# A change to a kernel

A Trainium2 kernel in Tile. Each change is traced through the code before it is run; then its result is given, and at the end why.

## The inputs

From the reference program:

~~~python
D_MODEL = 1024
BATCH = 1
SEQ = 1024
DEPTH = 1
PLE_DIM = 256
NORM_EPS = 1e-6
SSD_HEADS = 8
SSD_HEAD_DIM = 64
SSD_WIDTH = SSD_HEADS * SSD_HEAD_DIM
SSD_GROUPS = 2
SSD_STATE = 128
SSD_CONV = 4
SSD_CHUNK = 128
SSD_CONV_CH = SSD_WIDTH + 2 * SSD_GROUPS * SSD_STATE
DIFF_HEADS = 4
DIFF_QK_DIM = 32
DIFF_V_DIM = 2 * DIFF_QK_DIM
DIFF_QK_WIDTH = DIFF_HEADS * 2 * DIFF_QK_DIM
DIFF_WIDTH = DIFF_HEADS * DIFF_V_DIM
Q_BLOCK = 128
REL_BUCKETS = 32
REL_MAX_DIST = 128
MLSTM_HEADS = 4
MLSTM_HEAD_DIM = 64
MLSTM_WIDTH = MLSTM_HEADS * MLSTM_HEAD_DIM
MLSTM_CHUNK = 128
MIX_WIDTH = SSD_WIDTH + DIFF_WIDTH + MLSTM_WIDTH
FFN_HIDDEN = 256 * (-(-(8 * D_MODEL) // (3 * 256)))
IN_SPLITS = (SSD_WIDTH, SSD_CONV_CH, SSD_HEADS,
             DIFF_QK_WIDTH, DIFF_QK_WIDTH, DIFF_WIDTH,
             MLSTM_WIDTH, MLSTM_WIDTH, MLSTM_WIDTH, MLSTM_WIDTH, MLSTM_HEADS, MLSTM_HEADS)
IN_COLS = sum(IN_SPLITS)
kernel_name = "hybrid_ssd_diffattn_mlstm_trunk"
~~~

The reference program's inputs, by name, type and shape:

~~~text
x: float32 [1, 1024, 1024]
p: float32 [1, 1, 1024, 256]
norm1_w: float32 [1, 1024]
w_in: float32 [1, 1024, 3344]
ssd_conv_w: float32 [1, 4, 1024]
ssd_conv_b: float32 [1, 1024]
ssd_dt_bias: float32 [1, 8]
ssd_a_log: float32 [1, 8]
ssd_d: float32 [1, 8]
ssd_norm_w: float32 [1, 512]
diff_lq1: float32 [1, 32]
diff_lk1: float32 [1, 32]
diff_lq2: float32 [1, 32]
diff_lk2: float32 [1, 32]
diff_norm_w: float32 [1, 64]
rel_bias: float32 [32, 4]
mlstm_i_bias: float32 [1, 4]
mlstm_f_bias: float32 [1, 4]
mlstm_norm_w: float32 [1, 256]
w_out: float32 [1, 1024, 1024]
norm2_w: float32 [1, 1024]
w_ffn_gate: float32 [1, 1024, 2816]
w_ffn_up: float32 [1, 1024, 2816]
w_ffn_down: float32 [1, 2816, 1024]
ple_gate_w: float32 [1, 1024, 1024]
ple_proj_w: float32 [1, 256, 1024]
final_norm_w: float32 [1024]
~~~

## The kernel

This version passes the check below. Parts that the changes do not touch are left out, as marked.

~~~python
import math
from contextlib import ExitStack, contextmanager
import numpy as np
import concourse.bass as bass
import concourse.tile as tile
from concourse import mybir
from concourse.masks import make_identity
from concourse._compat import with_exitstack
F32 = mybir.dt.float32
F32R = mybir.dt.float32r
AF = mybir.ActivationFunctionType
ALU = mybir.AluOpType
AX = mybir.AxisListType
PSUM = bass.MemoryType.PSUM
DRAM = bass.MemoryType.DRAM
P = 128
S = 1024
D = 1024
NT = S // P
KT = D // P
H2 = 512
EPS = 1e-6
FF = 2816
NF = FF // P
FGROUPS = [2] * 11
C_Z, C_XBC, C_DT, C_DQ, C_DK, C_DV = 0, 512, 1536, 1544, 1800, 2056
C_MQ, C_MK, C_MV, C_MO, C_MI = 2312, 2568, 2824, 3080, 3336
SMALL = 99
def layout(i):
# ... lines 30 to 38 left out
    tiles = [w[:, c:c + P] for c in c0]
# ... lines 40 to 42 left out
    gu = np.stack([np.asarray(i["w_ffn_gate"])[0], np.asarray(i["w_ffn_up"])[0]])
# ... lines 44 to 47 left out
    def col(v, n):
        return np.asarray(v).reshape(n, P).T
    def row(v):
        return np.broadcast_to(np.asarray(v).reshape(1, -1), (P, np.asarray(v).size))
    cwt = np.asarray(i["ssd_conv_w"])[0].reshape(4, 8, P).transpose(2, 1, 0).reshape(P, 32)
    dsk = np.asarray(i["ssd_d"])[0].reshape(4, 2).T
    o["small"] = np.concatenate([
        cwt, col(i["ssd_conv_b"], 8), col(i["ssd_norm_w"], 4), col(i["mlstm_norm_w"], 2),
        np.tile(np.asarray(i["diff_norm_w"])[0], 2)[:, None], np.repeat(dsk, 64, axis=0),
# ... lines 57 to 68 left out
class InOrder:
    def __init__(self, tc, pe):
        self.tc, self.pe, self.last = tc, pe, None
    def _behind(self, ins):
        if self.last is not None:
            self.tc.add_manual_dep(ins.ins, self.last.name, mybir.DependencyInfo(
                mybir.DependencyClass.NoSync, mybir.DependencyReason.DATA), reason="program order")
        self.last = ins.ins
        return ins
    def matmul(self, *args, **kw):
        return self._behind(self.pe.matmul(*args, **kw))
    def transpose(self, *args, **kw):
        return self._behind(self.pe.transpose(*args, **kw))
@with_exitstack
def trunk(ctx: ExitStack, tc: tile.TileContext, a, out):
# ... lines 84 to 86 left out
    const = ctx.enter_context(tc.tile_pool(name="const", bufs=1))
    raw = ctx.enter_context(tc.tile_pool(name="raw", bufs=1))
    stream = ctx.enter_context(tc.tile_pool(name="stream", bufs=2))
    gp = ctx.enter_context(tc.tile_pool(name="gp", bufs=4))
    ymp = ctx.enter_context(tc.tile_pool(name="ymp", bufs=2))
    dram = ctx.enter_context(tc.tile_pool(name="dram", bufs=1, space=DRAM))
    def right(name, bufs=1):
        return tc.alloc_tile_pool(name=name, bufs=bufs, side="right", reuse_waits="tile")
    def left(name, bufs=1):
        return tc.alloc_tile_pool(name=name, bufs=bufs, side="left", reuse_waits="tile")
    def psum(name, bufs):
        return tc.alloc_tile_pool(name=name, bufs=bufs, space=PSUM, reuse_waits="tile")
    ident = const.tile([P, P], F32, name="ident")
    make_identity(nc, ident)
    ones = const.tile([P, P], F32, name="ones")
    pool.memset(ones, 1.0)
    tri = const.tile([P, P], F32, name="tri")
    pool.affine_select(tri, ones, pattern=[[1, P]], compare_op=ALU.is_ge, fill=0.0, base=0, channel_multiplier=-1)
    mhalf = const.tile([P, 16], F32, name="mhalf")
    pool.memset(mhalf, -0.5)
    def split(src, hi, lo, eng):
        act.copy(hi, src)
        eng.tensor_tensor(lo, src, hi.bitcast(F32), ALU.subtract)
    def load_split(src, hi, lo, eng, pl=None, bufs=1):
        r_ = (pl or raw).tile([P] + list(hi.shape)[1:], F32, tag="raw", name="raw", bufs=bufs)
        sync.dma_start(r_, src)
        split(r_, hi, lo, eng)
    def mm3_steps(ps, pairs):
        n = len(pairs)
        for i, (lh, ll, rh, rl) in enumerate(pairs):
            pe.matmul(ps, lh, rh, start=(i == 0), stop=False)
            pe.matmul(ps, lh, rl, start=False, stop=False)
            pe.matmul(ps, ll, rh, start=False, stop=(i == n - 1))
            yield
    def mm3(ps, pairs):
        for _ in mm3_steps(ps, pairs):
            pass
    up = left("up", 4)
    def parts(half, name):
        return [[up.tile([P, 4, H2], F32R, tag="AB"[half], name=f"{name}{half}{i}{j}") for j in range(2)]
                for i in range(2)]
    uT = [parts(half, "uT") for half in range(2)]
    def uh(half, k):
        return uT[half][0][k // 4][:, k % 4, :]
    def ul(half, k):
        return uT[half][1][k // 4][:, k % 4, :]
    pj = psum("pj", 2)
    zp = right("zp", 1)
    p1pre = right("p1pre", 1)
    dv = p1pre.tile([P, NT, 256], F32, name="dv")
    p0 = right("p0", 1)
    arena = ymp.tile([P, 4 * H2], F32, tag="ym", name="arena")
    used = [0]
    def carve(parts_, *shape):
        n = math.prod(shape)
        v = arena[0:parts_, used[0]:used[0] + n]
        used[0] += n
        return v if len(shape) == 1 else v.rearrange(
            "p (a b) -> p a b", b=shape[1]) if len(shape) == 2 else v.rearrange(
            "p (a b c) -> p a b c", b=shape[1], c=shape[2])
    gt = carve(P, NT, 16)
    ps0 = psum("ps0", 2)
    GW = 272
    wdvh = p0.tile([P, KT, GW], F32R, name="wdvh")
    wdvl = p0.tile([P, KT, GW], F32R, name="wdvl")
    sm = const.tile([P, SMALL], F32, name="sm")
    lq = p0.tile([P, P], F32, name="lq")
    buckets = p0.tile([32, 388], F32, name="buckets")
# ... lines 155 to 164 left out
    n2w = sm[:, 75:83]
    n1w = sm[:, 83:91]
    fnw = sm[:, 91:99]
    def rstd(ps, n, width, pl, eps=None):
        ms = pl.tile([P, width], F32, tag=f"ms{width}", name="ms", bufs=1)
        if eps is None:
            dve.tensor_scalar(ms, ps, 1.0 / n, EPS, ALU.mult, ALU.add)
        else:
            dve.scalar_tensor_tensor(ms, ps, 1.0 / n, eps, ALU.mult, ALU.add)
        rs = pl.tile([P, width], F32, tag=f"rs{width}", name="rs", bufs=1)
        pool.tensor_tensor(rs, ms, mhalf[:, :width], ALU.pow)
        return rs
    def token_rstd(sq, ps, n, pl):
        nt = sq.shape[-1] // P
        for t in range(nt):
            pe.matmul(ps[:, t:t + 1], sq[:, t * P:(t + 1) * P], ones[:, 0:1], start=True, stop=True)
        return rstd(ps[:, 0:nt], n, nt, pl)
    def spread(rs, pb):
        for t in range(rs.shape[-1]):
            pe.transpose(pb[:, t * P:(t + 1) * P], rs[:, t:t + 1].to_broadcast([P, P]), ident)
    @contextmanager
    def late(n):
        tc.cur_priority += n
        yield
        tc.cur_priority -= n
    def w_tile():
        return stream.tile([P, 2, KT, P], F32R, tag="st8", name="w")
    def split_w(src, w):
        for k in range(0, KT, 2):
            split(src[:, k:k + 2], w[:, 0, k:k + 2], w[:, 1, k:k + 2], pool)
    def load_w(src):
        w = w_tile()
        r_ = raw.tile([P, KT, P], F32, tag="raw", name="raw")
        sync.dma_start(r_, src)
        split_w(r_, w)
        return w
    KS = ((5, 6), (4, 5))
    XQ = 4
    xt = [[gp.tile([P, 4, H2], F32, tag="g8", name="xt") for _ in range(2)] for _ in range(2)]
    def x_tokens(t0, n):
        half, c = t0 // H2, slice(t0 % H2, t0 % H2 + n)
        return [xt[half][k // 4][:, k % 4, c] for k in range(KT)]
    def load_x(t0, n):
        half, m = t0 // H2, H2 // n
        for k in range(0, KT, m):
            sync.dma_start(xt[half][k // 4][:, k % 4:k % 4 + m, t0 % H2:t0 % H2 + n],
                           x[k * P:(k + m) * P, t0:t0 + n].rearrange("(i p) s -> p i s", p=P))
    def x_squares(t0, n):
        v = x_tokens(t0, n)
        ssq = p0.tile([P, n], F32, tag="ssq", name="ssq", bufs=2)
        act.activation(ssq, v[0], AF.Square)
        for k in range(1, KT):
            sq = p0.tile([P, n], F32, tag="sq", name="sq", bufs=4)
            act.activation(sq, v[k], AF.Square)
            dve.tensor_tensor(ssq, ssq, sq, ALU.add)
        return token_rstd(ssq, ps0.tile([P, 4], F32, tag="st", name="st", bufs=1), D, p0)
    def norm1(t0, n, rs):
        half, c = t0 // H2, slice(t0 % H2, t0 % H2 + n)
        pb = ps0.tile([P, n], F32, tag="rb", name="rb", bufs=1)
        spread(rs, pb)
        for k, v in enumerate(x_tokens(t0, n)):
            un = p0.tile([P, n], F32, tag="un", name="un", bufs=3)
            dve.scalar_tensor_tensor(un, v, n1w[:, k:k + 1], pb, ALU.mult, ALU.mult)
            split(un, uh(half, k)[:, c], ul(half, k)[:, c], dve)
    warm = p0.tile([P, 1], F32, name="warm")
# ... lines 230 to 232 left out
    wqk = ymp.tile([P, 2, KT, P], F32, tag="ym", name="wqk")
    wdv = []
    for kk in range(0, KT, 2):
# ... lines 236 to 238 left out
        w_ = p0.tile([P, 2, GW], F32, tag="wdv", name="wdv", bufs=4)
# ... lines 240 to 244 left out
    skew = dram.tile([4, P * 384], F32, name="skew")
    rows = dram.tile([4, 384], F32, name="rows")
    def bias_rows():
        pb = pj.tile([4, 384], F32, tag="pj", name="pb")
        pe.matmul(pb, rb, oh, start=True, stop=True)
        bs = p0.tile([4, 384], F32, name="bs")
        act.copy(bs, pb)
        sync.dma_start(rows, bs)
        sync.dma_start(skew.rearrange("h (p u) -> p h u", u=384), rows[None].to_broadcast([P, 4, 384]))
# ... lines 254 to 262 left out
    q_d = [dram.tile([P, 4, S], F32, name=f"q_d{i}") for i in range(2)]
    k_d = [dram.tile([P, 4, S], F32, name=f"k_d{i}") for i in range(2)]
    def qk_evac(dst, parts_, scale):
        def evac(ps, half):
            c = slice(half * H2, (half + 1) * H2)
            t_ = gp.tile([P, 4, H2], F32, tag="g8", name="qk")
            act.activation(t_[:, 0, :], ps, AF.Copy, scale=scale)
            dve.tensor_copy(t_[:, 1, :].bitcast(F32R), t_[:, 0, :])
            dve.tensor_tensor(t_[:, 2, :], t_[:, 0, :], t_[:, 1, :], ALU.subtract)
            for r, part in enumerate(parts_):
                sync.dma_start(dst[r * 32:(r + 1) * 32, :, c].rearrange("d m s -> (d m) s"), t_[:, 1 + part, :])
        return evac
    def q_evac(hp):
        return qk_evac(q_d[hp], (0, 0, 1, 1), -(32.0 ** -0.5))
    def k_evac(hp):
        return qk_evac(k_d[hp], (0, 1, 0, 1), 1.0)
    def proj_pairs(w, half):
        return [(w[:, 0, k, :], w[:, 1, k, :], uh(half, k), ul(half, k)) for k in range(KT)]
    def dv_steps(half, t, name):
        c = slice(t * P, (t + 1) * P)
        ps = ps0.tile([P, GW], F32, tag="pd", name=name, bufs=4)
        return ps, mm3_steps(ps, [(uh(half, k)[:, c], ul(half, k)[:, c], wdvh[:, k, :], wdvl[:, k, :])
                                  for k in range(KT)])
    def dv_evac(half, t, ps):
        act.copy(dv[:, 4 * half + t, :], ps[:, 0:256])
        dve.tensor_copy(gt[:, 4 * half + t, :], ps[:, 256:272])
    pq, pk = (pj.tile([P, H2], F32, tag="pj", name=n) for n in ("pq", "pk"))
    pds = []
    for t0 in (0, 256):
# ... lines 292 to 295 left out
            ps, st = dv_steps(0, t, "pd")
# ... lines 297 to 310 left out
    pq, pk = (pj.tile([P, H2], F32, tag="pj", name=n) for n in ("pq", "pk"))
    for _ in zip(mm3_steps(pq, proj_pairs(wq, 1)), mm3_steps(pk, proj_pairs(wk, 1))):
# ... lines 313 to 316 left out
        ps, st = dv_steps(1, t, "pd")
        for _ in st:
# ... lines 319 to 325 left out
    SCB = 3
    psa = psum("psa", 2)
    def projections():
        n, w = 0, None
        while True:
# ... lines 331 to 333 left out
            else:
                w = w or load_w(a["w_tiles"][i])
                nxt = None
                for half in range(2):
                    ps = pj.tile([P, H2], F32, tag="pj", name="pj")
# ... lines 339 to 349 left out
    def next_w(n):
        for i, _ in jobs[n + 1:]:
            if i is not None:
                return load_w(a["w_tiles"][i])
        return None
# ... lines 355 to 357 left out
    def fill(us):
        owed[0] += us
        while owed[0] > 0 and done[0] < len(jobs):
            step()
    def step():
        if not running:
            running.append(projections())
        owed[0] -= next(running[0])
    def finish(n):
        while done[0] < n:
            step()
        owed[0] = 0.0
        if rest[0]:
            rest[0]()
            rest[0] = None
    G = (4.0, 2.5, 3.0, 3.0, 2.5)
    nacs = const.tile([P, NT, 8], F32, name="nacs")
    dtv = const.tile([P, NT, 8], F32, name="dtv")
    dst = const.tile([P, NT, 8], F32, name="dst")
    cdec = const.tile([P, NT, 8], F32, name="cdec")
    rg = const.tile([P, NT, 4], F32, name="rg")
    es = const.tile([P, NT, 4], F32, name="es")
    em = const.tile([P, NT, 4], F32, name="em")
    nlam = const.tile([P, 1], F32, name="nlam")
    acs_d = dram.tile([64, P], F32, name="acs_d")
    nmx_d = dram.tile([32, P], F32, name="nmx_d")
    wi_d = dram.tile([32, P], F32, name="wi_d")
# ... lines 385 to 407 left out
    pcs = psa.tile([P, 2, NT, 12], F32, tag="pt", bufs=6 - SCB, name="pcs")
# ... lines 409 to 411 left out
    cs = carve(P, 2, NT, 12)
# ... lines 413 to 421 left out
    ptr = psa.tile([P, 2, P], F32, tag="pt", bufs=6 - SCB, name="ptr")
# ... lines 423 to 432 left out
    psm = psa.tile([P, 4, 64], F32, tag="pt", bufs=6 - SCB, name="psm")
# ... lines 434 to 469 left out
    LATE = 600
    AHEAD = 3
    AW = 5
    L1, L2, L3 = 200, 0, -100
    R, F = (34, 42), (2.5, 0.8, 8.0)
    SF, ME, MF = (1.9, 1.9), 0.6, (2.2, 2.2, 2.2)
    bcg, xg = [], []
    def conv_job(i, dst_, j, d):
        prev = [None]
        def evac(ps, half):
            st = p1.tile([P, 3 + H2], F32, tag="cst", name="cst", bufs=2)
# ... lines 481 to 486 left out
            if not dst_:
                dst_.extend(gp.tile([P, 4, H2], F32, tag="g8", name="conv") for _ in range(2))
# ... lines 489 to 494 left out
    ym = [ymp.tile([P, 4, H2], F32, tag="ym", name=f"ym{i}") for i in range(2)]
    last_exp = [None]
    asum = const.tile([P, 2, 16], F32, name="asum")
    def attention(hp):
        tb = p1.tile([P, 1280], F32, tag="tb", name="tb", bufs=2)
        pool.memset(tb[:, 256:1024], 0.0)
        for hl, o in ((0, 1024), (1, 0)):
# ... lines 502 to 506 left out
        def load_keys(i):
            ks[i] = p1.tile([P, 4, H2], F32R, tag="ks", name="ks", bufs=2)
            pool.dma_start(ks[i], k_d[hp][:, :, i * H2:(i + 1) * H2])
        for qb in (range(NT - 1, -1, -1) if hp == 0 else range(NT)):
# ... lines 511 to 514 left out
            q_ = p1.tile([P, 4, P], F32R, tag="qs", name="qs", bufs=2)
            pool.dma_start(q_, q_d[hp][:, :, qb * P:(qb + 1) * P])
            def col(hl, b, qb=qb):
                return b if hl == 0 or qb == 0 else (b - (qb - 1)) % (qb + 1)
            def runs(hl):
                o = []
                for b in range(qb + 1):
                    if o and col(hl, b) == o[-1][2] + o[-1][1] and col(hl, b) % 4 and b % 4:
                        o[-1][1] += 1
                    else:
                        o.append([b, 1, col(hl, b)])
                return o
# ... lines 527 to 529 left out
    def head(hp, qb, hl, q_, ks, tb, col, runs, pv):
# ... lines 531 to 533 left out
        nm = p1.tile([P, 4], F32, tag="nm", name="nm", bufs=6)
        rs0 = asum[:, qb // 4, 4 * (qb % 4) + 2 * hp + hl:4 * (qb % 4) + 2 * hp + hl + 1]
        rs = p1.tile([P, 1], F32, tag="rs", name="rs", bufs=6)
        t_ = tb[:, 1280 - kl:1280] if hl == 0 else tb[:, 0:kl] if qb else tb[:, P:2 * P]
        for m in range(2):
            hm = 2 * hl + m
            if qb >= 4:
                em_ = p1.tile([P, S], F32, tag=f"e{m}", name="e", bufs=3 - m)
            elif m == 0:
                em_ = p1.tile([P, S], F32, tag=f"e{hl}", name="e", bufs=3 - hl)
# ... lines 544 to 546 left out
            for c0 in range(0, qb + 1, 4):
                ps = psa.tile([P, H2], F32, tag="sc", name="sc", bufs=SCB)
# ... lines 549 to 562 left out
        with late(L2):
            rr_ = p1.tile([P, 1], F32, tag="rr", name="rr", bufs=6)
# ... lines 565 to 568 left out
        for b0 in range(0, qb + 1, 4):
            n = min(4, qb + 1 - b0)
            tp = psa.tile([P, 4, P], F32, tag="pt", bufs=6 - SCB, name="tp")
# ... lines 572 to 574 left out
            t_ = zp.tile([P, 4, P], F32, tag="t2", name="aT", bufs=3)
# ... lines 576 to 578 left out
            if hl == 0 and b0 == 0:
                pv[0] = psa.tile([P, P], F32, tag="pt", bufs=6 - SCB, name="pv")
# ... lines 581 to 588 left out
        order = [(hp, qb) for hp in range(2) for qb in (range(NT - 1, -1, -1) if hp == 0 else range(NT))
                 for _ in range(2)]
        rate = [R[hp] / (4 * sum(qb + AW for qb in range(NT))) for hp in range(2)]
        src = (head_ for hp in range(2) for head_ in attention(hp))
# ... lines 593 to 623 left out
    mq = [p2.tile([P, 2, H2], F32, name=f"mq{i}") for i in range(2)]
    mk = [p2.tile([P, 2, H2], F32, name=f"mk{i}") for i in range(2)]
    v1 = p2.tile([P, NT, 4, 65], F32, name="v1")
    pool.memset(v1[:, :, :, 64:65], 1.0)
    def mx(shape, name):
        return psx.tile([P] + shape, F32, tag="mx", name=name)
    p2a = right("p2a", 1)
    def copy_job(i, dst_, j, scale):
        def evac(ps, half):
            act.activation(dst_[half][:, j, :], ps, AF.Copy, scale=scale)
        return i, evac
    def v_job(i, j):
        def evac(ps, half):
            st = zp.tile([P, H2], F32, tag="t2", name="vst", bufs=3)
            act.copy(st, ps)
            def by_token():
                tp = mx([4, P], "vtp")
                for b in range(4):
                    pe.transpose(tp[:, b, :], st[:, b * P:(b + 1) * P], ident)
                dve.tensor_copy(v1[:, 4 * half:4 * half + 4, 2 * j:2 * j + 2, 0:64],
                                tp.rearrange("p b (h e) -> p b h e", h=2))
            return by_token
        return i, evac
    state = [None, None]
    cst = [p2.tile([P, 4, 65], F32, name=f"cst{i}") for i in range(2)]
    for i in range(2):
        pool.memset(cst[i], 0.0)
    def ssd_chunk(c, g):
        half, cc = c // 4, slice((c % 4) * P, (c % 4 + 1) * P)
# ... lines 653 to 656 left out
        ar = p2a.tile([P, 4, P], F32, tag="ar", name="ar", bufs=3)
        sync.dma_start(ar, acs_d[c * 8 + 4 * g:c * 8 + 4 * g + 4, :].rearrange("(o h) l -> o h l", o=1)
                       .to_broadcast([P, 4, P]))
        dm = p2a.tile([P, 4, P], F32, tag="dm", name="dm", bufs=3)
# ... lines 661 to 665 left out
        cbm = p2a.tile([P, P], F32, tag="cbm", name="cbm", bufs=2)
# ... lines 667 to 671 left out
        xdt = p2a.tile([P, 4, 64], F32, tag="xdt", name="xdt", bufs=3)
# ... lines 673 to 676 left out
        if c < NT - 1:
            pb_ = mx([P], "pb_")
            pe.transpose(pb_, bT, ident)
            bn = p2a.tile([P, P], F32, tag="bn", name="bn", bufs=2)
            act.copy(bn, pb_)
            xds = p2a.tile([P, 4, 64], F32, tag="xds", name="xds", bufs=2)
            dve.tensor_tensor(xds, xdt, dst[:, c, hs, None].to_broadcast([P, 4, 64]), ALU.mult)
        yield
        py = mx([2, P], "py")
# ... lines 686 to 693 left out
        if c < NT - 1:
            pst = mx([4, 64], "pst")
            pe.matmul(pst, bn, xds, start=True, stop=True)
            new = p2a.tile([P, 4, 64], F32, tag="prev", name="prev", bufs=4)
# ... lines 698 to 707 left out
        yield
    def pipeline(units, lag, fills):
        units = list(units)
        n = len(units)
        for u in range(n + lag * (len(fills) - 1)):
            for i, us in enumerate(fills):
                if 0 <= u - lag * i < n:
                    next(units[u - lag * i])
                    fill(us)
    def mlstm_chunk(c):
        half, cc = c // 4, slice((c % 4) * P, (c % 4 + 1) * P)
        qT = mq[half][:, :, cc]
        kT = mk[half][:, :, cc]
        w = p2.tile([P, 4, P], F32, tag="w", name="w", bufs=2)
# ... lines 722 to 724 left out
        wi = p2.tile([P, 2, P], F32, tag="wi", name="wi", bufs=2)
# ... lines 726 to 740 left out
        if c > 0:
            qw = p2.tile([P, 2, P], F32, tag="qw", name="qw", bufs=2)
            pool.tensor_tensor(qw, qT, wi, ALU.mult)
        if c < NT - 1:
            ke = p2.tile([P, 4, 64], F32, tag="ke", name="ke", bufs=2)
# ... lines 746 to 769 left out
        den = p2.tile([P, 4], F32, tag="den", name="den", bufs=2)
# ... lines 771 to 774 left out
        ht = p2.tile([P, 4, 64], F32, tag="ht", name="ht", bufs=2)
        dve.tensor_tensor(ht, pn[:, :, 0:64], den[:, :, None].to_broadcast([P, 4, 64]), ALU.mult)
        sq = p2.tile([P, 4, 64], F32, tag="hsq", name="hsq", bufs=1)
        dve.tensor_tensor(sq, ht, ht, ALU.mult)
        ss = p2.tile([P, 4], F32, tag="hss", name="hss", bufs=2)
# ... lines 780 to 800 left out
    sel = const.tile([P, 2], F32, name="sel")
# ... lines 802 to 804 left out
    dnw8 = const.tile([P, 1], F32, name="dnw8")
    dve.tensor_scalar(dnw8, dnw, 1.0 - (0.8 - 0.6 * math.exp(0.0)), None, ALU.mult)
    def z_job(j):
        def evac(ps, half):
            zt = t2("zt")
            act.activation(zt, ps, AF.Tanh, scale=0.5)
            dve.scalar_tensor_tensor(zt, zt, 1.0, ps, ALU.add, ALU.mult)
            y = xg[half][:, j, :]
            dve.scalar_tensor_tensor(y, zt, 0.5, y, ALU.mult, ALU.mult)
        return 18 + j, evac
    og = {}
    def o_job(j):
        def evac(ps, half):
            og[half, j] = t2("og", "og", 4)
            act.activation(og[half, j], ps, AF.Tanh, scale=0.5)
            dve.tensor_scalar(og[half, j], og[half, j], 0.5, 0.5, ALU.mult, ALU.add)
            if j == 1:
                with late(LATE * half):
                    o_gate(half)
                    split_y(half, ym[half], 1)
        return 22 + j, evac
    def o_gate(half):
        for j in range(2):
            y = ym[half][:, 2 + j, :]
            dve.tensor_tensor(y, y, og[half, j], ALU.mult)
    def ms_tile():
        return psn.tile([P, H2], F32, tag="ms", name="ms", bufs=1)
    def attention_norm(half):
        ps = ms_tile()
        for j in range(2):
            sq = zp.tile([P, H2], F32, tag="t2", name="sq", bufs=3)
# ... lines 836 to 841 left out
        for j in range(2):
            rx = zp.tile([P, 4, 2, 64], F32, tag="t2", name="rx", bufs=3)
# ... lines 844 to 862 left out
        pb = mx([H2], "pb") if half == 0 else ms_tile()
# ... lines 864 to 867 left out
    yT = [None, None]
    def split_y(half, src, i):
        if yT[half] is None:
            yT[half] = parts(half, "yT")
        for j in range(4):
            split(src[:, j, :], yT[half][0][i][:, j, :], yT[half][1][i][:, j, :], dve)
    ht_ = [[None, None], [None, None]]
    free8 = [(gp, "g8"), (gp, "g8"), (gp, "g8"), (ymp, "ym")]
    def load_h(half, jj):
        pl_, tg_ = free8[2 * half + jj]
        ht_[half][jj] = pl_.tile([P, 4, H2], F32, tag=tg_, name=f"h{half}{jj}")
        sync.dma_start(ht_[half][jj], x[jj * H2:(jj + 1) * H2, half * H2:(half + 1) * H2]
                       .rearrange("(i p) s -> p i s", p=P))
    p2c = right("p2c", 1)
    def t2(name, tag="t2", bufs=4):
        return p2c.tile([P, H2], F32, tag=tag, name=name, bufs=bufs)
    for jj in range(2):
        load_h(0, jj)
    sn = [ssd_norm(half) for half in range(2)]
    def ssd_norm_job(half):
        return None, lambda: next(sn[half])
    def y_job(half):
        def ready():
            with late(LATE * half):
                next(sn[half])
                split_y(half, xg[half], 0)
        return None, ready
# ... lines 895 to 913 left out
    for j in range(8):
        if j in (0, 7):
            w_ = stream.tile([P, 2, KT, P], F32R, tag="st8", name="wo")
            load_split(a["w_out"][j], w_[:, 0], w_[:, 1], dve)
        else:
            r_ = p3.tile([P, KT, P], F32, tag="raw", name="raw", bufs=3)
            sync.dma_start(r_, a["w_out"][j])
            w_ = p3.tile([P, 2, KT, P], F32R, name=f"wo{j}")
            split(r_, w_[:, 0], w_[:, 1], dve)
        wo.append(w_)
    pso = psum("pso", 1)
    u2T = [None, None]
    def h(half, j):
        return ht_[half][j // 4][:, j % 4, :]
    sq2 = {}
    def norm2(half, stat, wide):
        rs = token_rstd(sq2[half], stat(), D, const)
        yield
        pb = wide()
        spread(rs, pb)
        u2T[half] = parts(half, "u2T")
        for k in range(8):
            un = zp.tile([P, H2], F32, tag="t2", name="un", bufs=3)
            dve.scalar_tensor_tensor(un, h(half, k), n2w[:, k:k + 1], pb, ALU.mult, ALU.mult)
            split(un, u2T[half][0][k // 4][:, k % 4, :], u2T[half][1][k // 4][:, k % 4, :], dve)
        yield
    for half in range(2):
        if half == 1:
# ... lines 942 to 944 left out
            n2 = norm2(0, ms_tile, lambda: pso.tile([P, H2], F32, tag="rb2", name="rb2", bufs=1))
        order = (0, 7, 1, 2, 3, 4, 5, 6)
        for j in order:
            ps = pso.tile([P, H2], F32, tag="po", name="po", bufs=3)
# ... lines 949 to 951 left out
            if j == order[0]:
                ssq = zp.tile([P, H2], F32, tag="ssq", name="ssq", bufs=1)
                act.activation(ssq, h(half, j), AF.Square)
            else:
                sq = zp.tile([P, H2], F32, tag="t2", name="sq", bufs=3)
                act.activation(sq, h(half, j), AF.Square)
                pool.tensor_tensor(ssq, ssq, sq, ALU.add)
            if half == 1 and j in order[0:2]:
                next(n2)
        sq2[half] = ssq
    pso.release()
    psn.release()
    p3.release()
    pj.release()
    p4 = right("p4", 1)
    psf = psum("psf", 1)
    def u4(name):
        return p4.tile([P, S], F32R, tag="u4", name=name, bufs=12)
    f0 = 0
    for gsz in FGROUPS:
        fs = range(f0, f0 + gsz)
        f0 += gsz
        hid, wd, wgu = [], [], []
        for f in fs:
            if f % 2 == 0:
                gu, guh = (stream.tile([P, 2, KT, P], F32R, tag="st8", name="gu") for _ in range(2))
            else:
                gu = gp.tile([P, 2, KT, P], F32R, tag="g8", name="gu")
                guh = ymp.tile([P, 2, KT, P], F32R, tag="ym", name="guh")
            rp = (raw, 1) if f == 0 else (p4, 3)
            load_split(a["w_gu"][f, :, 0], guh[:, 0], gu[:, 0], dve, *rp)
            load_split(a["w_gu"][f, :, 1], guh[:, 1], gu[:, 1], dve if f == 0 else pool, *rp)
            wgu.append((guh, gu))
        for f in fs:
            wl, wh = u4("wl"), u4("wh")
            load_split(a["w_down"][f * P:(f + 1) * P, :], wh, wl, pool, p4, 3)
            wd.append((wh, wl))
            hid.append((u4("hh"), u4("hl")))
        for half in range(2):
            cs = slice(half * H2, (half + 1) * H2)
            for f, (guh, gu), (hh, hl) in zip(fs, wgu, hid):
                pg = psf.tile([P, H2], F32, tag="pg", name="pg", bufs=2)
                pu = psf.tile([P, H2], F32, tag="pu", name="pu", bufs=2)
                for g, ps in ((0, pg), (1, pu)):
                    mm3(ps, [(guh[:, g, k, :], gu[:, g, k, :], u2T[half][0][k // 4][:, k % 4, :],
                              u2T[half][1][k // 4][:, k % 4, :]) for k in range(KT)])
                    if f == 0 and half == 0:
                        if g == 0:
                            wide = lambda: psf.tile([P, H2], F32, tag="pd", name="rb2", bufs=4)
                            n2 = norm2(1, wide, wide)
                        next(n2)
                sl = zp.tile([P, H2], F32, tag="t2", name="sl", bufs=3)
                act.activation(sl, pg, AF.Silu)
                dve.tensor_tensor(sl, sl, pu, ALU.mult)
                split(sl, hh[:, cs], hl[:, cs], dve)
        if f0 == NF:
            pr0 = raw.tile([P, 2, H2], F32, tag="raw", name="pr", bufs=1)
            sync.dma_start(pr0, p[:, 0:H2].rearrange("(i p) s -> p i s", p=P))
            wph, wpl = (stream.tile([P, 2, D], F32R, tag="st8", name=nm) for nm in ("wph", "wpl"))
            for k in range(2):
                load_split(a["ple_proj_w"][k * P:(k + 1) * P, :], wph[:, k], wpl[:, k], dve, p4, 3)
            pp0 = ymp.tile([P, 2, 2, H2], F32R, tag="ym", name="pp0")
            ph_ = {0: (pp0[:, 0], pp0[:, 1])}
            split(pr0, *ph_[0], dve)
            wg = [gp.tile([P, 2, KT, P], F32R, tag="g8", name="wg")]
            load_split(a["ple_gate_w"][0], wg[0][:, 0], wg[0][:, 1], dve, p4, 3)
        for half in range(2):
            cs = slice(half * H2, (half + 1) * H2)
            for j in range(8):
                js = slice(j * P, (j + 1) * P)
                pd = psf.tile([P, H2], F32, tag="pd", name="pd", bufs=4)
                mm3(pd, [(wh[:, js], wl[:, js], hh[:, cs], hl[:, cs]) for (hh, hl), (wh, wl) in zip(hid, wd)])
                dve.tensor_tensor(h(half, j), h(half, j), pd, ALU.add)
    psf.release()
    p4.release()
    p5 = right("p5", 1)
    pse = psum("pse", 1)
    def load_p(t0, n):
        pr = raw.tile([P, 2, n], F32, tag="raw", name="pr", bufs=1)
        sync.dma_start(pr, p[:, t0:t0 + n].rearrange("(i p) s -> p i s", p=P))
        return pr
    def split_p(t0, n, pr):
        pp_ = ymp.tile([P, 2, 2, n], F32R, tag="ym", name="pp_")
        ph_[t0] = (pp_[:, 0], pp_[:, 1])
        split(pr, *ph_[t0], dve)
    for j in range(1, 8):
        r_ = (raw if j % 2 else p5).tile([P, KT, P], F32, tag="raw", name="raw", bufs=1)
        sync.dma_start(r_, a["ple_gate_w"][j])
        wg.append(p5.tile([P, 2, KT, P], F32R, name=f"wg{j}"))
        split(r_, wg[j][:, 0], wg[j][:, 1], dve)
    hT = [None, None]
    for half in range(2):
        hT[half] = parts(half, "hT")
        with late(LATE * half):
            for k in range(8):
                split(h(half, k), hT[half][0][k // 4][:, k % 4, :], hT[half][1][k // 4][:, k % 4, :], dve)
    groups = ((0, 512), (512, 256), (768, 256))
    def final_norm(t0, n, sums):
        half, cs = t0 // H2, slice(t0 % H2, t0 % H2 + n)
        nt = n // P
        ms = const.tile([P, nt], F32, tag=f"ms{nt}", name="ms", bufs=1)
        rs = const.tile([P, nt], F32, tag=f"rs{nt}", name="rs", bufs=1)
        for i, sq in enumerate(sums):
            st = pse.tile([P, 4], F32, tag="st", name="st", bufs=1)
            for t in range(nt):
                pe.matmul(st[:, t:t + 1], sq[:, t * P:(t + 1) * P], ones[:, 0:1], start=True, stop=True)
            if i == 0:
                dve.tensor_scalar(ms, st[:, 0:nt], 1.0 / D, EPS, ALU.mult, ALU.add)
            else:
                dve.scalar_tensor_tensor(ms, st[:, 0:nt], 1.0 / D, ms, ALU.mult, ALU.add)
        pool.tensor_tensor(rs, ms, mhalf[:, :nt], ALU.pow)
        yield
        pb = pse.tile([P, n], F32, tag="rb3", name="rb3", bufs=1)
        spread(rs, pb)
        for j in range(8):
            hj = h(half, j)[:, cs]
            dve.scalar_tensor_tensor(hj, hj, fnw[:, j:j + 1], pb, ALU.mult, ALU.mult)
            (act if t0 + n == S and j % 2 else sync).dma_start(out[j * P:(j + 1) * P, t0:t0 + n], hj)
        yield
    pend = None
    for t0, n in groups:
        half, cs = t0 // H2, slice(t0 % H2, t0 % H2 + n)
        last = t0 + n == S
        if t0:
            split_p(t0, n, load_p(t0, n))
        ph, pl = ph_[t0]
        for j in range(8):
            js = slice(j * P, (j + 1) * P)
            pp = pse.tile([P, n], F32, tag="pp", name="pp", bufs=2)
            mm3(pp, [(wph[:, k, js], wpl[:, k, js], ph[:, k, :], pl[:, k, :]) for k in range(2)])
            pg = pse.tile([P, n], F32, tag="pg", name="pg", bufs=3)
            mm3(pg, [(wg[j][:, 0, k], wg[j][:, 1, k], hT[half][0][k // 4][:, k % 4, cs],
                      hT[half][1][k // 4][:, k % 4, cs]) for k in range(KT)])
            sg = zp.tile([P, n], F32, tag="t2", name="sg", bufs=3)
# ... lines 1086 to 1089 left out
            if j == 0:
                ssq = (p5 if t0 == 512 else zp).tile([P, n], F32, tag="ssq", name="ssq", bufs=1)
                act.activation(ssq, hj, AF.Square)
            else:
                sq = zp.tile([P, n], F32, tag="t2", name="sq", bufs=3)
# ... lines 1095 to 1100 left out
    for _ in pend:
# ... lines 1102 to 1106 left out
_INS = ["x", "p", "buckets", "w_dvg", "w_tiles", "w_out", "w_gu", "w_down",
        "ple_gate_w", "ple_proj_w", "small"]
def kernel(**inputs):
# ... lines 1110 to 1115 left out
    for name in _INS:
        arr = laid[name]
        arrays[f"in_{name}_dram"] = arr
        args[name] = nc.dram_tensor(f"in_{name}_dram", arr.shape, mybir.dt.from_np(arr.dtype),
                                    kind="ExternalInput").ap()
    res = nc.dram_tensor("out_0_dram", (D, S), F32, kind="ExternalOutput").ap()
# ... lines 1122 to 1126 left out
~~~

## The check

Each version is built for the chip and then run in the instruction-level simulator with its race detector on. The run must end, and the outputs must be finite and agree with the reference within bounds. A version can fail by a data race, a semaphore race, a deadlock, NaN or inf, wrong values, a read of memory that it has not written, or a refusal by the build. The simulator fills memory that was never written with NaN and refuses most reads of bytes that still belong to an earlier tile. Tile gives a tile its slot at its first write; tiles of one tag take their slots in the order in which the code first writes them, while other ready work may be reordered; a deadlock over slots is found when the kernel is built.

## Change 1, to the kernel above

~~~diff
--- before.py
+++ after.py
@@ -22,7 +22,6 @@
 EPS = 1e-6
 FF = 2816
 NF = FF // P
-FGROUPS = [2] * 11
 C_Z, C_XBC, C_DT, C_DQ, C_DK, C_DV = 0, 512, 1536, 1544, 1800, 2056
 C_MQ, C_MK, C_MV, C_MO, C_MI = 2312, 2568, 2824, 3080, 3336
 SMALL = 99
@@ -922,21 +921,23 @@
             split(r_, w_[:, 0], w_[:, 1], dve)
         wo.append(w_)
     pso = psum("pso", 1)
-    u2T = [None, None]
     def h(half, j):
         return ht_[half][j // 4][:, j % 4, :]
+    h_d = [[dram.tile([P, 4, H2], F32, name=f"h_d{half}{jj}") for jj in range(2)] for half in range(2)]
     sq2 = {}
     def norm2(half, stat, wide):
         rs = token_rstd(sq2[half], stat(), D, const)
         yield
         pb = wide()
         spread(rs, pb)
-        u2T[half] = parts(half, "u2T")
         for k in range(8):
-            un = zp.tile([P, H2], F32, tag="t2", name="un", bufs=3)
-            dve.scalar_tensor_tensor(un, h(half, k), n2w[:, k:k + 1], pb, ALU.mult, ALU.mult)
-            split(un, u2T[half][0][k // 4][:, k % 4, :], u2T[half][1][k // 4][:, k % 4, :], dve)
-        yield
+            dve.scalar_tensor_tensor(h(half, k), h(half, k), n2w[:, k:k + 1], pb, ALU.mult, ALU.mult)
+            yield
+    def block(pl, tag, name, bufs=4):
+        return [pl.tile([P, 4, H2], F32R, tag=tag, name=name + x, bufs=bufs) for x in "hl"]
+    def split_block(src, blk, k, eng):
+        split(src, blk[0][:, k, :], blk[1][:, k, :], eng)
+    B = {}
     for half in range(2):
         if half == 1:
             with late(LATE):
@@ -956,8 +957,13 @@
                 sq = zp.tile([P, H2], F32, tag="t2", name="sq", bufs=3)
                 act.activation(sq, h(half, j), AF.Square)
                 pool.tensor_tensor(ssq, ssq, sq, ALU.add)
-            if half == 1 and j in order[0:2]:
+            act.dma_start(h_d[half][j // 4][:, j % 4, :], h(half, j))
+            if half == 1 and j == order[0]:
                 next(n2)
+            if half == 1 and j == order[1]:
+                B[1], B[2] = block(up, "A", "B11"), block(up, "A", "B21")
+                for k, _ in enumerate(n2):
+                    split_block(h(0, k), B[1 + k // 4], k % 4, dve)
         sq2[half] = ssq
     pso.release()
     psn.release()
@@ -965,64 +971,253 @@
     pj.release()
     p4 = right("p4", 1)
     psf = psum("psf", 1)
-    def u4(name):
-        return p4.tile([P, S], F32R, tag="u4", name=name, bufs=12)
-    f0 = 0
-    for gsz in FGROUPS:
-        fs = range(f0, f0 + gsz)
-        f0 += gsz
-        hid, wd, wgu = [], [], []
-        for f in fs:
-            if f % 2 == 0:
-                gu, guh = (stream.tile([P, 2, KT, P], F32R, tag="st8", name="gu") for _ in range(2))
-            else:
-                gu = gp.tile([P, 2, KT, P], F32R, tag="g8", name="gu")
-                guh = ymp.tile([P, 2, KT, P], F32R, tag="ym", name="guh")
-            rp = (raw, 1) if f == 0 else (p4, 3)
-            load_split(a["w_gu"][f, :, 0], guh[:, 0], gu[:, 0], dve, *rp)
-            load_split(a["w_gu"][f, :, 1], guh[:, 1], gu[:, 1], dve if f == 0 else pool, *rp)
-            wgu.append((guh, gu))
-        for f in fs:
-            wl, wh = u4("wl"), u4("wh")
-            load_split(a["w_down"][f * P:(f + 1) * P, :], wh, wl, pool, p4, 3)
-            wd.append((wh, wl))
-            hid.append((u4("hh"), u4("hl")))
-        for half in range(2):
-            cs = slice(half * H2, (half + 1) * H2)
-            for f, (guh, gu), (hh, hl) in zip(fs, wgu, hid):
-                pg = psf.tile([P, H2], F32, tag="pg", name="pg", bufs=2)
-                pu = psf.tile([P, H2], F32, tag="pu", name="pu", bufs=2)
-                for g, ps in ((0, pg), (1, pu)):
-                    mm3(ps, [(guh[:, g, k, :], gu[:, g, k, :], u2T[half][0][k // 4][:, k % 4, :],
-                              u2T[half][1][k // 4][:, k % 4, :]) for k in range(KT)])
-                    if f == 0 and half == 0:
-                        if g == 0:
-                            wide = lambda: psf.tile([P, H2], F32, tag="pd", name="rb2", bufs=4)
-                            n2 = norm2(1, wide, wide)
-                        next(n2)
-                sl = zp.tile([P, H2], F32, tag="t2", name="sl", bufs=3)
-                act.activation(sl, pg, AF.Silu)
-                dve.tensor_tensor(sl, sl, pu, ALU.mult)
-                split(sl, hh[:, cs], hl[:, cs], dve)
-        if f0 == NF:
+    hid_d = [dram.tile([P, S], F32, name=f"hid_d{f}") for f in range(NF)]
+    def sub(out_, x0, x1, eng=None):
+        (eng or dve).tensor_tensor(out_, x0, x1, ALU.subtract)
+    def w8_slots():
+        yield gp, "g8", 4
+        yield ymp, "ym", 2
+        for _ in range(2):
+            yield p4, "T", 6
+        while True:
+            for sl in ((gp, "g8", 4), (gp, "g8", 4), (gp, "g8", 4), (ymp, "ym", 2), (p4, "w8", 1),
+                       (gp, "g8", 4), (ymp, "ym", 2)):
+                yield sl
+    slots = w8_slots()
+    def w8(name):
+        pl, tag, bufs = next(slots)
+        return pl.tile([P, 2, 2, 4, P], F32R, tag=tag, name=name, bufs=bufs)
+    A = {}
+    def first_weights(f, sA):
+        r_ = stream.tile([P, 2, KT, P], F32, tag="st8", name="rgu", bufs=2)
+        sync.dma_start(r_, a["w_gu"][f])
+        a11, a12, a21, a22 = r_[:, 0, 0:4], r_[:, 0, 4:8], r_[:, 1, 0:4], r_[:, 1, 4:8]
+        def part(i, t, eng):
+            A[f, i] = t
+            return t[:, 0], t[:, 1], eng
+        X, Y = w8("wX"), w8("wY")
+        split(a11, *part(1, X[:, 1], dve))
+        split(a12, *part(2, Y[:, 0], pool))
+        yield
+        dve.tensor_tensor(sA, a21, a22, ALU.add)
+        split(sA, *part(5, X[:, 0], dve))
+        yield
+        sub(sA, sA, a11)
+        split(sA, *part(6, Y[:, 1], dve))
+        yield
+        Z = w8("wZ")
+        sub(sA, a12, sA)
+        split(sA, *part(3, Z[:, 0], dve))
+        yield
+        sub(a11, a11, a21)
+        split(a11, *part(7, Z[:, 1], pool))
+        yield
+        if f % 2 == 0:
+            V[0] = w8("wV")
+        split(a22, *part(4, V[0][:, f % 2], pool))
+        yield
+    V = [None]
+    bank, kept = {}, {}
+    def acc(ps, w, b, first, last):
+        for k in range(4):
+            pe.matmul(ps, w[:, 0, k, :], b[0][:, k, :], start=first and k == 0, stop=False, skip_group_check=True)
+            pe.matmul(ps, w[:, 0, k, :], b[1][:, k, :], start=False, stop=False, skip_group_check=True)
+            pe.matmul(ps, w[:, 1, k, :], b[0][:, k, :], start=False, stop=last and k == 3, skip_group_check=True)
+    def keep(f, i, ps):
+        pl, tag, bufs = (zp, "t2", 3) if i == 5 else (p4, "ot", 4)
+        kept[f, i] = pl.tile([P, H2], F32, tag=tag, name=f"c{i}", bufs=bufs)
+        act.copy(kept[f, i], ps)
+    def product(f, i):
+        if i in (1, 2, 5):
+            tag, bufs = {1: ("a", 3), 2: ("b", 2), 5: ("c", 3)}[i]
+            bank[f, tag] = psf.tile([P, H2], F32, tag=tag, name=tag, bufs=bufs)
+        ps = bank[f, {1: "a", 6: "a", 7: "a", 4: "a", 2: "b", 5: "c", 3: "c"}[i]]
+        acc(ps, A[f, i], B[i], i in (1, 2, 5), i in (2, 3, 4))
+        if i in (1, 5, 6):
+            keep(f, i, ps)
+        elif i in (2, 3):
+            g = kept[f, 1 if i == 2 else 6]
+            dve.tensor_tensor(g, g, ps, ALU.add)
+            act.activation(g, g, AF.Silu)
+        elif i == 7:
+            u, g = kept[f, 5], kept[f, 6]
+            dve.tensor_tensor(u, u, ps, ALU.add)
+            pool.tensor_tensor(u, u, g, ALU.mult)
+            sync.dma_start(hid_d[f][:, H2:], u)
+        else:
+            g = kept[f, 1]
+            dve.tensor_tensor(g, g, ps, ALU.mult)
+            sync.dma_start(hid_d[f][:, 0:H2], g)
+    sA2 = raw.tile([P, 2, 4, P], F32, tag="raw", name="sA", bufs=1)
+    fw = [first_weights(f, sA2[:, f]) for f in range(2)]
+    def both(i):
+        for f in range(2):
+            product(f, i)
+    for w_ in fw:
+        next(w_)
+    product(0, 1)
+    wide = lambda: psf.tile([P, H2], F32, tag="c", name="rb2", bufs=3)
+    n2 = norm2(1, wide, wide)
+    next(n2)
+    product(0, 2)
+    B[5], B[3] = block(up, "B", "T1"), block(up, "B", "B22")
+    for k in range(4):
+        next(n2)
+        sub(h(0, k), h(1, k), h(0, k))
+        split_block(h(0, k), B[5], k, dve)
+    product(1, 1)
+    product(1, 2)
+    for w_ in fw:
+        next(w_)
+    both(5)
+    B[6] = block(p4, "T", "T2", 6)
+    for k in range(4):
+        next(n2)
+        sub(h(0, k), h(1, 4 + k), h(0, k))
+        split_block(h(0, k), B[6], k, dve)
+    for w_ in fw:
+        next(w_)
+    both(6)
+    for k in range(4):
+        split_block(h(1, 4 + k), B[3], k, pool)
+    for k in range(4):
+        sub(h(0, 4 + k), h(0, 4 + k), h(0, k))
+    for w_ in fw:
+        next(w_)
+    both(3)
+    B[7] = block(p4, "T", "T3", 6)
+    for k in range(4):
+        sub(h(1, k), h(1, 4 + k), h(1, k))
+        split_block(h(1, k), B[7], k, dve)
+    for w_ in fw:
+        next(w_)
+    both(7)
+    B[4] = block(p4, "T", "T4", 6)
+    for k in range(4):
+        split_block(h(0, 4 + k), B[4], k, dve)
+    for w_ in fw:
+        for _ in w_:
+            pass
+    last = [(0, 4), (1, 4)]
+    for f in range(2, NF):
+        sA = raw.tile([P, 4, P], F32, tag="raw", name="sA", bufs=1)
+        for _ in first_weights(f, sA):
+            pass
+        for i in (5, 1):
+            product(f, i)
+        for fi in last:
+            product(*fi)
+        for i in (2, 6, 3, 7):
+            product(f, i)
+        last = [(f, 4)]
+    for fi in last:
+        product(*fi)
+    psf.release()
+    p4.release()
+    NP = NF // 2
+    p4 = right("p4b", 1)
+    psd = psum("psd", 1)
+    hp, sr = [], []
+    def load_pair(k):
+        pl, tag = ((up, "B"), (up, "B"), (up, "A"), (up, "A"), (up, "A"), (up, "A"), (up, "B"), (up, "B"))[k] \
+            if k < 8 else (p4, "hp")
+        t_ = pl.tile([P, 2, 2, H2], F32, tag=tag, name="hp", bufs=4 if k < 8 else 3)
+        for i in range(2):
+            sync.dma_start(t_[:, i].rearrange("p t s -> p (t s)"), hid_d[k + i * NP])
+        hp.append(t_)
+    w2 = a["w_down"].rearrange("(i k p) c -> i k p c", i=2, k=NP)
+    blocks = {1: [(0, 0)], 2: [(1, 0)], 5: [(0, 1), (1, 1)], 6: [(0, 0)], 7: [(0, 0), (0, 1)], 3: [(1, 0)], 4: [(1, 1)]}
+    wr_slots = [0]
+    def load_blocks(i, k0):
+        n = 4 // len(blocks[i])
+        wr_slots[0] += 1
+        pl, tag, bufs = ((ymp, "ym", 2), (p4, "wr", 1))[int(k0 > 0) if i == 4 else wr_slots[0] % 2]
+        t_ = pl.tile([P, n, len(blocks[i]), H2], F32, tag=tag, name="wr", bufs=bufs)
+        n = min(n, NP - k0)
+        for j, (hh_, oh_) in enumerate(blocks[i]):
+            sync.dma_start(t_[:, 0:n, j, :], w2[hh_, k0:k0 + n, :, oh_ * H2:(oh_ + 1) * H2]
+                           .rearrange("k p c -> p k c"))
+        return t_
+    def units():
+        u = 0
+        while True:
+            for sl in ((stream, "st8", 2), (stream, "st8", 2), (gp, "g8", 4), (p4, "u8", 1)):
+                yield sl
+    def last_units():
+        while True:
+            for sl in ((p4, "u8", 1), (p4, "sr", 3), (p4, "sr", 3), (p4, "sr", 3)):
+                yield sl
+    unit_slots = [units()]
+    def unit(i, k, w):
+        pl, tag, bufs = next(unit_slots[0])
+        t_ = pl.tile([P, 2, 2, H2], F32R, tag=tag, name="un", bufs=bufs)
+        b11, b12, b21, b22 = (hp[k][:, x, y] for x in range(2) for y in range(2))
+        s_ = sr[k // 4][:, k % 4] if sr else None
+        if i == 5:
+            dve.tensor_tensor(s_, w[:, 0], w[:, 1], ALU.add)
+            sub(b11, b12, b11)
+        elif i == 6:
+            sub(s_, s_, w[:, 0])
+            sub(b11, b22, b11)
+        elif i == 7:
+            sub(w[:, 0], w[:, 0], w[:, 1])
+            sub(b12, b22, b12)
+        elif i == 3:
+            sub(s_, w[:, 0], s_)
+        elif i == 4:
+            sub(b21, b21, b11)
+        x_ = s_ if i in (5, 6, 3) else w[:, 0]
+        y_ = {1: b11, 2: b21, 5: b11, 6: b11, 7: b12, 3: b22, 4: b21}[i]
+        split(x_, t_[:, 0, 0], t_[:, 0, 1], pool)
+        split(y_, t_[:, 1, 0], t_[:, 1, 1], dve)
+        return t_
+    pd = {}
+    goal = {1: (0, 0), 2: (0, 0), 5: (1, 1), 6: (1, 0), 7: (1, 1), 3: (1, 0), 4: (0, 1)}
+    for i in (1, 2, 5, 6, 7, 3, 4):
+        tag = "a" if i in (1, 6, 7, 4) else "b"
+        if i in (1, 2, 5):
+            pd[tag] = [psd.tile([P, H2], F32, tag=tag, name="pd", bufs=4) for _ in range(4)]
+        if i == 5:
+            sr += [p4.tile([P, 4, H2], F32, tag="sr", name="sr", bufs=3) for _ in range(3)]
+        if i == 4:
+            unit_slots[0] = last_units()
             pr0 = raw.tile([P, 2, H2], F32, tag="raw", name="pr", bufs=1)
-            sync.dma_start(pr0, p[:, 0:H2].rearrange("(i p) s -> p i s", p=P))
+            sync.dma_start(pr0, p[:, H2:S].rearrange("(i p) s -> p i s", p=P))
             wph, wpl = (stream.tile([P, 2, D], F32R, tag="st8", name=nm) for nm in ("wph", "wpl"))
-            for k in range(2):
-                load_split(a["ple_proj_w"][k * P:(k + 1) * P, :], wph[:, k], wpl[:, k], dve, p4, 3)
-            pp0 = ymp.tile([P, 2, 2, H2], F32R, tag="ym", name="pp0")
-            ph_ = {0: (pp0[:, 0], pp0[:, 1])}
-            split(pr0, *ph_[0], dve)
-            wg = [gp.tile([P, 2, KT, P], F32R, tag="g8", name="wg")]
-            load_split(a["ple_gate_w"][0], wg[0][:, 0], wg[0][:, 1], dve, p4, 3)
-        for half in range(2):
-            cs = slice(half * H2, (half + 1) * H2)
-            for j in range(8):
+        for k in range(NP):
+            if i == 1:
+                load_pair(k)
+            n = 4 // len(blocks[i])
+            if k % n == 0:
+                wr = load_blocks(i, k)
+            t_ = unit(i, k, wr[:, k % n])
+            for j in range(4):
                 js = slice(j * P, (j + 1) * P)
-                pd = psf.tile([P, H2], F32, tag="pd", name="pd", bufs=4)
-                mm3(pd, [(wh[:, js], wl[:, js], hh[:, cs], hl[:, cs]) for (hh, hl), (wh, wl) in zip(hid, wd)])
-                dve.tensor_tensor(h(half, j), h(half, j), pd, ALU.add)
-    psf.release()
+                ps = pd[tag][j]
+                pe.matmul(ps, t_[:, 0, 0, js], t_[:, 1, 0], start=i in (1, 2, 5) and k == 0, stop=False, skip_group_check=True)
+                pe.matmul(ps, t_[:, 0, 0, js], t_[:, 1, 1], start=False, stop=False, skip_group_check=True)
+                pe.matmul(ps, t_[:, 0, 1, js], t_[:, 1, 0], start=False, stop=i in (2, 3, 4) and k == NP - 1,
+                          skip_group_check=True)
+                if k == NP - 1:
+                    half, oh_ = goal[i]
+                    hj = h(half, 4 * oh_ + j)
+                    dve.tensor_tensor(hj, hj, ps, ALU.add)
+            if i == 1 and k == 3:
+                for half in range(2):
+                    for jj in range(2):
+                        pl_, tg_ = free8[2 * half + jj]
+                        ht_[half][jj] = pl_.tile([P, 4, H2], F32, tag=tg_, name=f"h{half}{jj}")
+                        sync.dma_start(ht_[half][jj], h_d[half][jj])
+            if i == 4 and k == 2:
+                pp0 = ymp.tile([P, 2, 2, H2], F32R, tag="ym", name="pp0")
+                ph_ = {H2: (pp0[:, 0], pp0[:, 1])}
+                split(pr0, *ph_[H2], pool)
+                for kk in range(2):
+                    load_split(a["ple_proj_w"][kk * P:(kk + 1) * P, :], wph[:, kk], wpl[:, kk], pool)
+            if i == 4 and k == 5:
+                wg = [gp.tile([P, 2, KT, P], F32R, tag="g8", name="wg")]
+                load_split(a["ple_gate_w"][0], wg[0][:, 0], wg[0][:, 1], dve)
+    psd.release()
     p4.release()
     p5 = right("p5", 1)
     pse = psum("pse", 1)
@@ -1040,12 +1235,12 @@
         wg.append(p5.tile([P, 2, KT, P], F32R, name=f"wg{j}"))
         split(r_, wg[j][:, 0], wg[j][:, 1], dve)
     hT = [None, None]
-    for half in range(2):
+    for half in (1, 0):
         hT[half] = parts(half, "hT")
-        with late(LATE * half):
+        with late(LATE * (1 - half)):
             for k in range(8):
                 split(h(half, k), hT[half][0][k // 4][:, k % 4, :], hT[half][1][k // 4][:, k % 4, :], dve)
-    groups = ((0, 512), (512, 256), (768, 256))
+    groups = ((512, 512), (0, 256), (256, 256))
     def final_norm(t0, n, sums):
         half, cs = t0 // H2, slice(t0 % H2, t0 % H2 + n)
         nt = n // P
@@ -1066,13 +1261,13 @@
         for j in range(8):
             hj = h(half, j)[:, cs]
             dve.scalar_tensor_tensor(hj, hj, fnw[:, j:j + 1], pb, ALU.mult, ALU.mult)
-            (act if t0 + n == S and j % 2 else sync).dma_start(out[j * P:(j + 1) * P, t0:t0 + n], hj)
+            (act if t0 == 256 and j % 2 else sync).dma_start(out[j * P:(j + 1) * P, t0:t0 + n], hj)
         yield
     pend = None
     for t0, n in groups:
         half, cs = t0 // H2, slice(t0 % H2, t0 % H2 + n)
-        last = t0 + n == S
-        if t0:
+        last = t0 == 256
+        if t0 != H2:
             split_p(t0, n, load_p(t0, n))
         ph, pl = ph_[t0]
         for j in range(8):
@@ -1088,7 +1283,7 @@
             hj = h(half, j)[:, cs]
             dve.tensor_tensor(hj, hj, sg, ALU.add)
             if j == 0:
-                ssq = (p5 if t0 == 512 else zp).tile([P, n], F32, tag="ssq", name="ssq", bufs=1)
+                ssq = (p5 if t0 == 0 else zp).tile([P, n], F32, tag="ssq", name="ssq", bufs=1)
                 act.activation(ssq, hj, AF.Square)
             else:
                 sq = zp.tile([P, n], F32, tag="t2", name="sq", bufs=3)
~~~

### Trace

1. The diff, hunk by hunk.
 - `FGROUPS` goes.
 - `u2T` goes. Four DRAM tiles `h_d` arrive, `norm2` now scales `h` in place and yields per k, and `block`, `split_block` and `B` are new.
 - In the `w_out` loop, each `h(half, j)` is sent to `h_d`, and `B[1]`, `B[2]` (tag A of `up`) are filled from half 0.
 - The gate/up stage becomes seven products. PSUM tags are a/b/c with 3/2/3 bufs; p4 tags are T (6), ot (4) and w8 (1); results go to `hid_d`.
 - The down stage becomes seven products. PSUM tags are a/b with 4 each; `p4b` tags are hp, wr, u8 and sr; `h` is reloaded from `h_d`.
 - The last stage runs half 1 first: `groups`, `last`, the `ssq` pool, `ph_` and the output DMA engine change.

2. Algebra of the first stage. With A11, A12 = gate k 0..3, 4..7 and A21, A22 = up, `first_weights` gives A5 = a21+a22, A6 = A5-a11, A3 = a12-A6, A7 = a11-a21 and A4 = a22. On the right: T1 = h(1,k)-h(0,k); T2 = h(1,4+k)-T1; then `sub(h(0, 4 + k), h(0, 4 + k), h(0, k))` gives B21-T2, and T3 = h(1,4+k)-h(1,k).
 - C11 = M1+M2: `kept[f,1]` plus bank b, then Silu.
 - Bank a after 6 is M1+M6. Bank c after 3 is M5+M3. Their sum is C12, then Silu.
 - Bank a after 7, plus kept M5, is C22, multiplied by the gate of half 1 and sent to `hid_d[f][:, H2:]`.
 - Bank a after 4 is C21, because T4's sign is reversed. It is multiplied by `kept[f,1]`. All four quadrants close.

3. Is half 1 normalised before T1 reads it? The first `next(n2)` does only the rstd. The next four scale k = 0..3, each just before its T1 `sub`. Four more scale k = 4..7, each before its T2 `sub`. For half 0, `enumerate(n2)` gives k = 0..7 into `B[1 + k // 4]`. Correct.

4. Is the unnormalised `h` lost? `act.dma_start(h_d[half][j // 4][:, j % 4, :], h(half, j))` precedes any in-place scaling in code, and Tile orders the overwrite after the DMA's read. All 8 j of both halves are stored, and the reload reads those four tiles.

5. Generator steps: each `first_weights` yields after (1,2), 5, 6, 3, 7 and 4. The calls before `both(5)`, `both(6)`, `both(3)`, `both(7)` are the second to fifth, so each A exists before use. `V[0]` is made by f = 0 and used by f = 1.

6. g8 and ym slots. `ht_` holds three of four g8 and one of two ym. X0 takes the free g8 and Y0 the free ym; X1 and Y1 take tag T.
 - Z0 and Z1 (g8) come after `both(6)`. X0 is free after `both(5)`, and ht00's last read is the sub of step 2, before Z0.
 - V01 takes ht10's slot (last read by T3). Z2 takes ht01's (last read by B4). X2 and V23 take Y0's and ht11's slots.
 - The cycle of seven then gives X4 ym, Y4 w8, Z4 g8, V45 ym, and X5, Y5, Z5 g8.

7. Does V45 deadlock? X4 takes X2's slot; V45 needs the slot of X4, read by (4,5) and (4,1), or that of V23, read by product (3,4), which the code places after (4,5) and (4,1). Those two need X4 and Z-independent data, with banks c and a free. The PE chain does not need V45 until (4,4). V45's copy therefore waits on work that does not wait on it, even on ACT, since (3,4) needs no later ACT work. No cycle.

8. Tag T: X1, Y1, T2 pair, T3 pair fill 6. The T4 pair takes X1 (free after 5) and Y1 (free after 6). Tag ot: (0,1), (1,1), (0,6), (1,6) fill 4; `kept[2,1]` finds (0,6) free after product (0,7). Later, at most three are live. zp t2 holds the kept 5s in three slots, freed after 7.

9. PSUM: 3+2+3 = 8 banks. Bank a holds f = 0, 1, 2 until (0,4). The c tag has the stat tile, pb, (0,c), and then (1,c) in the stat tile's slot. Each group has its own bank and sets `start` only on its first matmul at k = 0, so later products accumulate on set bits. ACT and DVE read between products. The Trainium skill's "PSUM — Partial Sum Buffer" page allows a synchronised read of a partial sum inside a group; Tile supplies the ordering. Every DVE instruction takes one PSUM input, and Pool only SBUF.

10. Space, in bytes. p4: T 49152 + ot 8192 + w8 8192 = 65536. raw 4096, stream 16384, gp 32768, ymp 16384, up 65536, visible zp 8192. Sum 208896. Visible const is about 3.6 KB (three 512, 396, four 256, three 128, asum 128, small ones), a little more with padding: about 212700. The "SBUF" page of the Trainium skill gives roughly 208 KiB usable, 212992. It fits narrowly.
 - Cross-check: the passing attention stage holds dv 8192, tb 10240, e 20480, ks 16384, qs 4096, cst 4120 and small tiles, about 64 KB beside the same long-lived pools. That leaves p4 about 1.4 KB above a level known to fit, and any hidden tile narrows this. `p4b` is hp 24576 + wr 8192 + u8 8192 + sr 24576 = 65536, the same.

11. Down stage algebra. `w2` splits FF into halves of 11 tiles; `blocks` names (K half, output half). 5 sums (0,1) and (1,1) = A21+A22; 6 subtracts (0,0); 7 is (0,0)-(0,1); 3 is A12 minus the retained S2; 4 is A22. On hp: b11 becomes T1 then T2; b12 becomes T3 at 7, after its last raw use at 5; b22 stays raw for 3; b21 becomes B21-T2. `goal`: C11 gets 1 and 2; C22 gets b after 5 and a after 7; C12 gets a after 6 and b after 3; C21 gets a after 4. Correct.

12. Trips: i = 1 loads wr at k = 0, 4, 8 with the tail at 3 rows; i = 5 loads at 0, 2, 4, 6, 8, 10 with the tail at 1. `k % n` never reaches an unloaded row. sr index k = 10 is `sr[2][:, 2]`, written in pass 5. The hp tiles fill four B, four A and three p4 slots. Loads of `hid_d[k]` and `hid_d[k + 11]` follow both column writes.

13. Does pp0 hang? At i = 4, k = 2 the ym slots hold ht11 and wr (rows 0..3), whose last reader is unit (4,3), later in code and on ACT and Pool, as pp0's split is. The slot is given at the first write, so pp0's split is not ready, while unit (4,3) is ready and goes ahead. Its own slot is sr, free after pass 3. Rows from k = 4 use `p4` wr, not ym, so nothing else queues behind pp0. raw stays with pr0 until then, and units do not use raw. It closes under the stated reordering.

14. Reload at i = 1, k = 3: three g8 and one ym; the units then rotate in the fourth g8 and wr in the other ym. The first use of `h` is at k = 10. wph and wpl take st8 after pass 3, when `last_units` no longer uses st8.

15. Last stage: `ph_[H2]` is loaded from `p[:, H2:S]`; the (0,256) and (256,256) groups use `load_p`. hT tags B then A follow the hp releases. Lines around the final sums are partly left out; the printed parts are consistent.

16. Weighing: algebra, liveness and banks close. The riskiest access is pp0's first write into ym, closed by `int(k0 > 0) if i == 4`, which keeps later wr tiles out of ym. The remaining doubts are the narrow SBUF sum and the slot waits of steps 7 and 13. The forecast is a pass.

Verdict before the run: it passes the check (chance of passing: 80 in 100).

### Result

The version passed the check. It also gave the right result on a Trainium2 chip.

## Why change 1 passed

A near version deadlocked:

~~~text
DeadlockException: Deadlock detected!
Tile wr_9881 (needed by I-9882, InstDMACopy from kernel.py::1138) is waiting for a slot of tag 'ym' of pool 'ymp' (bufs=2); all of that tag's slots are held by h11_8546, pp0_9860.
Tile raw_10038 (needed by I-10039, InstDMACopy from kernel.py::1236) is waiting for a slot of tag 'raw' (without tag= or offset=, a tile's tag is its name) of pool 'raw' (bufs=1); all of that tag's slots are held by raw_10028.
Tile hT101_10064 (needed by I-10075, InstTensorCopy from kernel.py::107) is waiting for a slot of tag 'B' of pool 'up' (bufs=4); all of that tag's slots are held by hT100_10063, hT110_10065, hp_8590, hp_8610.
[cut]
~~~

From that version to this one:

~~~diff
--- before.py
+++ after.py
@@ -1132,5 +1132,5 @@
         n = 4 // len(blocks[i])
         wr_slots[0] += 1
-        pl, tag, bufs = ((ymp, "ym", 2), (p4, "wr", 1))[wr_slots[0] % 2]
+        pl, tag, bufs = ((ymp, "ym", 2), (p4, "wr", 1))[int(k0 > 0) if i == 4 else wr_slots[0] % 2]
         t_ = pl.tile([P, n, len(blocks[i]), H2], F32, tag=tag, name="wr", bufs=bufs)
         n = min(n, NP - k0)
@@ -1185,5 +1185,4 @@
             sync.dma_start(pr0, p[:, H2:S].rearrange("(i p) s -> p i s", p=P))
             wph, wpl = (stream.tile([P, 2, D], F32R, tag="st8", name=nm) for nm in ("wph", "wpl"))
-            pwr = p4.tile([P, 2, D], F32, tag="wr", name="pwr", bufs=1)
         for k in range(NP):
             if i == 1:
@@ -1211,10 +1210,9 @@
                         sync.dma_start(ht_[half][jj], h_d[half][jj])
             if i == 4 and k == 2:
-                for kk in range(2):
-                    sync.dma_start(pwr[:, kk], a["ple_proj_w"][kk * P:(kk + 1) * P, :])
-                    split(pwr[:, kk], wph[:, kk], wpl[:, kk], pool)
                 pp0 = ymp.tile([P, 2, 2, H2], F32R, tag="ym", name="pp0")
                 ph_ = {H2: (pp0[:, 0], pp0[:, 1])}
                 split(pr0, *ph_[H2], pool)
+                for kk in range(2):
+                    load_split(a["ple_proj_w"][kk * P:(kk + 1) * P, :], wph[:, kk], wpl[:, kk], pool)
             if i == 4 and k == 5:
                 wg = [gp.tile([P, 2, KT, P], F32R, tag="g8", name="wg")]
~~~

The place most likely to break was pass `i == 4` of the down stage. There `pp0` takes a `ym` slot at `k == 2` and keeps it until the first output group reads `ph_[H2]`, in banks of `pse`, opened after `psd.release()`. `h11` holds the other `ym` slot.

By count, `wr_slots` reaches 24 before this pass (3+3+6+3+6+3). The near version therefore put load 25 in `p4`, load 26 (`k0` = 4) in `ym`, and load 27 in `p4`. Load 26 is written after `pp0`. The message shows this: `wr_9881` waits for tag `ym`, held by `h11_8546` and `pp0_9860`. Pass 4 cannot finish without those rows, and `pp0`'s readers come after pass 4. The `raw` and `hT101` waits are likely consequences.

With `int(k0 > 0) if i == 4`, rows 0..3 use `ym` before `pp0`, and both later loads use tag `wr`. `pp0` then waits only for units up to (4,3), which do not need it. The rule: a slot goes out at first write, in code order within a tag, as the task's slot rule says, and returns only after its holder's last use, read or write. Moving the `ple_proj_w` load from `pwr` to `raw` does not decide the `ym` wait; either half alone was not run.

The trace in hindsight. Step 13 decided it, and step 16 named the same line as the riskiest: once rows from `k = 4` leave `ym`, no row load or unit of the pass waits behind `pp0`. Its "nothing else queues behind pp0" holds for tag `ym` only: the `ple_proj_w` loads in tag `raw` wait until `pp0`'s split has read `pr0`, but no unit of the pass needs them. One wording is false, in step 9: "Every DVE instruction takes one PSUM input"; the `sub` calls take none, and the printed rule is at most one. Recounts agree: 208896 bytes in step 10, 65536 for each `p4`, 8 banks, tails of 3 rows and 1 row. The pass settles the narrow space sum and the slot waits of steps 7 and 13, which leaned on reordering of ready work. Step 10's const sum and step 15 rested partly on left-out lines.

To carry over. When a tile that outlives a loop takes a slot of a rotating tag, count the alternation through all passes and check that no later first write in that loop needs the same tag while long-lived tiles hold all of that tag's slots.
